# A change to a kernel

A Trainium2 kernel in Tile for eight cores. Each change is traced through the code before it is run; then its result is given, and at the end why.

## The inputs

From the reference program:

~~~python
D_MODEL = 1024
BATCH = 1
SEQ = 512
DEPTH = 1
GRID_W = 64
CTX_LEN = 256
N_MOD = 6
NORM_EPS = 1e-6
FOURIER_GROUPS = 4
FOURIER_GROUP_DIM = 64
FOURIER_WIDTH = FOURIER_GROUPS * FOURIER_GROUP_DIM
DIFF_HEADS = 6
DIFF_HEAD_DIM = 64
DIFF_VALUE_DIM = 2 * DIFF_HEAD_DIM
DIFF_QK_WIDTH = DIFF_HEADS * 2 * DIFF_HEAD_DIM
DIFF_V_WIDTH = DIFF_HEADS * DIFF_VALUE_DIM
IN_WIDTH = FOURIER_WIDTH + 2 * DIFF_QK_WIDTH + DIFF_V_WIDTH
MIX_WIDTH = FOURIER_WIDTH + DIFF_V_WIDTH
QUERY_BLOCK = 128
ROPE_BASE = 10000.0
ROPE_AXIS_DIM = DIFF_HEAD_DIM // 2
N_EXPERTS = 64
TOP_K = 8
N_EXPERT_GROUPS = 8
TOP_K_GROUPS = 4
D_EXPERT = 256
ROUTED_SCALE = 2.5
EXPERT_BLOCK = 128
kernel_name = "hybrid_fourier_diffattn_moe_dit"
_drawn_inputs = setup_float32
def setup_float32(seed: int = 0) -> dict:
    key = jax.random.key(0)
    ks = jax.random.split(key, 26)
    def nrm(k, shape, scale):
        return jax.random.normal(k, shape, jnp.float32) * scale
    def gain(k, shape):
        return 1.0 + 0.1 * jax.random.normal(k, shape, jnp.float32)
    d = D_MODEL
    return {
        "x": nrm(ks[0], (BATCH, SEQ, d), 1.0),
        "c": nrm(ks[1], (BATCH, d), 1.0),
        "ctx": nrm(ks[2], (BATCH, CTX_LEN, d), 1.0),
        "c_ctx": nrm(ks[3], (d,), 1.0),
        "w_mod": nrm(ks[4], (DEPTH, d, N_MOD * d), d ** -0.5),
        "b_mod": nrm(ks[5], (DEPTH, N_MOD * d), 0.02),
        "g_attn_pre": gain(ks[6], (DEPTH, d)),
        "g_attn_post": gain(ks[7], (DEPTH, d)),
        "w_in": nrm(ks[8], (DEPTH, d, IN_WIDTH), d ** -0.5),
        "w_fourier": nrm(ks[9], (DEPTH, FOURIER_GROUPS, FOURIER_GROUP_DIM, FOURIER_GROUP_DIM), FOURIER_GROUP_DIM ** -0.5),
        "lambda_q1": nrm(ks[10], (DEPTH, DIFF_HEAD_DIM), 0.1),
        "lambda_k1": nrm(ks[11], (DEPTH, DIFF_HEAD_DIM), 0.1),
        "lambda_q2": nrm(ks[12], (DEPTH, DIFF_HEAD_DIM), 0.1),
        "lambda_k2": nrm(ks[13], (DEPTH, DIFF_HEAD_DIM), 0.1),
        "g_subln": gain(ks[14], (DEPTH, DIFF_VALUE_DIM)),
        "w_out": nrm(ks[15], (DEPTH, MIX_WIDTH, d), MIX_WIDTH ** -0.5),
        "g_ffn_pre": gain(ks[16], (DEPTH, d)),
        "g_ffn_post": gain(ks[17], (DEPTH, d)),
        "w_router": nrm(ks[18], (DEPTH, d, N_EXPERTS), d ** -0.5),
        "router_bias": nrm(ks[19], (DEPTH, N_EXPERTS), 0.01),
        "w_gate": nrm(ks[20], (DEPTH, N_EXPERTS, d, D_EXPERT), d ** -0.5),
        "w_up": nrm(ks[21], (DEPTH, N_EXPERTS, d, D_EXPERT), d ** -0.5),
        "w_down": nrm(ks[22], (DEPTH, N_EXPERTS, D_EXPERT, d), D_EXPERT ** -0.5),
        "ws_gate": nrm(ks[23], (DEPTH, d, D_EXPERT), d ** -0.5),
        "ws_up": nrm(ks[24], (DEPTH, d, D_EXPERT), d ** -0.5),
        "ws_down": nrm(ks[25], (DEPTH, D_EXPERT, d), D_EXPERT ** -0.5),
    }
def setup_float32(seed=0):
    import zlib
    import numpy as np
    out = dict(_drawn_inputs(seed))
    spreads = {}
    factors = {}
    for name, (base, spread) in spreads.items():
        noise = np.random.default_rng([zlib.crc32(name.encode()), seed]).standard_normal(out[name].shape)
        drawn = base * np.exp(spread * noise) if base else spread * noise
        out[name] = jnp.asarray(drawn.astype(out[name].dtype))
    for name, factor in factors.items():
        out[name] = (out[name] * factor).astype(out[name].dtype)
    return out
def setup_inputs():
    return {k: jnp.asarray(v).astype(jnp.bfloat16) for k, v in setup_float32(0).items()}
~~~

## The kernel

This version passes the check below. Parts that the changes do not touch are left out, as marked.

~~~python
import numpy as np
from concourse import bass, mybir
F32 = mybir.dt.float32
F16 = mybir.dt.float16
BF = mybir.dt.bfloat16
AL = mybir.AluOpType
AF = mybir.ActivationFunctionType
AX = mybir.AxisListType
ALL = ("core_a", "core_b", "hbm")
G8 = [list(range(8))]
EPS = 1e-6
X = 3
TIERS = (3, 8, 24)
XT = 24
NB = 8 + X
def input_shard_spec():
    return {
        "c": (None, ALL),
        "c_ctx": (ALL,),
        "w_mod": (None, ALL, None),
        "x": (None, ALL, None),
        "ctx": (None, ALL, None),
    }
def _tables():
# ... lines 25 to 32 left out
    row, col = np.repeat(np.arange(8), 64), np.tile(np.arange(64), 8)
# ... lines 34 to 64 left out
def kernel(tc, ins, outs):
# ... lines 66 to 78 left out
    ds = bass.ds
    def mm(o, l, r, start, stop):
        return nc.tensor.matmul(o, l, r, start=start, stop=stop, skip_group_check=True)
    from contextlib import ExitStack
    with ExitStack() as es:
        P = es.enter_context(tc.sbuf_pool(name="keep", bufs=1))
        mrecv = P.tile([128, 8, 32], F32, name="mrecv")
        mrecv2 = P.tile([128, 8, 32], F32, name="mrecv2")
        xrecv = P.tile([128, 8, 64], F16, name="xrecv")
        hall = nc.dram_tensor("hall", [640, 1088], BF)
        wall = P.tile([64, 8, 64], F16, name="wall")
        yrecv = P.tile([128, 2, 8, 512], BF, name="yrecv")
        yd = [nc.dram_tensor(f"yd{i}", [640, 1024], BF) for i in range(2)]
        orecv = P.tile([128, 8, 512], BF, name="orecv")
        wg = P.tile([128, 8, 2, 8, 256], BF, name="wg")
# ... lines 94 to 99 left out
        def bcast(dst, src, i, **kw):
            inc = cc.remote_dma_broadcast_einops(dst, src, remote_sem=sem[i], **kw)
            cc.wait_inc(sem[i], inc, acquire=[dst])
        es1 = ExitStack()
        S1 = es1.enter_context(tc.sbuf_pool(name="s1", bufs=1))
        wd = P.tile([128, 8, 2, 1024], BF, name="wd")
        over2 = wd[:].rearrange("p e f d -> p (e f d)")
        cT = P.tile([128, 2], BF, name="cT")
        wmod = over2[:, 0:6144]
        xo = over[0:96, 4608:5632]
        consts = S1.tile([128, 1280], F16, name="consts")
# ... lines 111 to 114 left out
        vr = S1.tile([81, 128], BF, name="vr")
        lamt = S1.tile([128, 4, 64], BF, name="lamt")
        wi = over2[:, 6144:10240].rearrange("p (i k c) -> p i k c", i=4, k=8)
        rank = S1.tile([128, 2], F32, name="rank")
        wf = S1.tile([64, 2, 64], BF, name="wf")
        cs64 = S1.tile([64, 128], F16, name="cs64")
        dft = over[:, 12288:16384].bitcast(F16).rearrange("p (c t n) -> p c t n", c=2, t=4)
        wr = P.tile([128, 8, 64], BF, name="wr")
        rb = P.tile([64, 64], BF, name="rb")
        esel = P.tile([64, 8, 128], F16, name="esel")
        wo = S1.tile([128, 8, 1024], BF, name="wo")
        last, depth = [], [4]
        def bulk(o, i):
            d = nc.sync.dma_start(out=o, in_=i)
            if len(last) >= 4:
                tc.add_manual_dep(d.ins, last[-depth[0]].ins.name, mybir.DependencyInfo(
                    mybir.DependencyClass.Sync, mybir.DependencyReason.DATA), reason="pace bulk loads")
            last.append(d)
            return d
        def small(o, i):
            nc.gpsimd.dma_start(out=o, in_=i)
# ... lines 136 to 146 left out
        kc = P.tile([128, 196], F16, name="kc")
# ... lines 148 to 150 left out
        ones = P.tile([128, 128], BF, name="ones")
        nc.gpsimd.memset(ones[:], 1.0)
        identb = P.tile([128, 128], BF, name="identb")
        nc.vector.tensor_copy(identb[:], ident)
        four = over[:, 5632:6144].bitcast(F16)
        b2 = S1.tile([128, 256], F16, name="b2")
        epst = P.tile([128, 1], F32, name="epst")
        nc.gpsimd.memset(epst[:], EPS)
        nc.scalar.preload_act_table_set("natural_log_exp_and_others")
        def after(d, p, sync=True):
            tc.add_manual_dep(d.ins, p.ins.name, mybir.DependencyInfo(
                mybir.DependencyClass.Sync if sync else mybir.DependencyClass.NoSync, mybir.DependencyReason.DATA), reason="order")
        def table(name, prior):
            after(nc.scalar.preload_act_table_set(name), prior, False)
        def sigm(dst, src):
            e_ = nc.scalar.activation(dst, src, AF.Exp, scale=-1.0)
            nc.vector.tensor_scalar(dst, dst, 1.0e30, 1.0, AL.min, AL.add)
            nc.vector.reciprocal(dst, dst)
            return e_
        def powm(dst, src, mean_n):
            nc.scalar.activation(dst, src, AF.Ln, scale=1.0 / mean_n, bias=epst[:])
            nc.scalar.activation(dst, dst, AF.Exp, scale=-0.5)
        modx = P.tile([128, 48], F32, name="modx")
        modc = P.tile([128, 16], F32, name="modc")
        vcol = P.tile([128, 81], F32, name="vcol")
        ax = P.tile([128, 8], F32, name="ax")
        ac = P.tile([128, 8], F32, name="ac")
        gm2 = P.tile([128, 8], F32, name="gm2")
        a2 = P.tile([128, 8], F32, name="a2")
        gm5 = P.tile([128, 8], F32, name="gm5")
        gsub = P.tile([128, 1], F32, name="gsub")
        xT = P.tile([128, 8, 64], F32, name="xT")
        lam = P.tile([128, 1], F32, name="lam")
        gmb = P.tile([128, 512], F16, name="gmb")
        x1t = P.tile([128, 512], F16, name="x1t")
        sel64 = P.tile([128, 128], F32, name="sel64")
        send = S1.tile([128, 512], F16, name="send")
        with tc.psum_pool(name="ps1", bufs=1) as PS, tc.sbuf_pool(name="w1", bufs=1) as W:
            th = W.tile([128, 2], F32, name="th")
            sigm(th[:], cT[:])
            sl16 = P.tile([128, 2], F16, name="sl16")
            nc.vector.tensor_tensor(sl16[:], th[:], cT[:], AL.mult)
            pm = PS.tile([128, 512], F32, name="pm", tag="m", bufs=2)
            for j in range(16):
                mm(pm[:, 2 * j:2 * j + 2], wmod[:, j * 128:(j + 1) * 128], sl16[:], True, True)
            msend = S1.tile([128, 32], F32, name="msend")
# ... lines 197 to 210 left out
            ss = W.tile([96, 1], F32, name="ss")
            nc.scalar.activation(xn[:], xo[:], AF.Square, accum_out=ss[:])
            rs = W.tile([96, 1], F32, name="rs")
# ... lines 214 to 216 left out
            pt = PS.tile([128, 8, 128], F16, name="pt", tag="t", bufs=1)
            for k in range(8):
                nc.tensor.transpose(pt[:, k, 0:96], xn[:, k * 128:(k + 1) * 128], ident[0:96, 0:96])
            hs = W.tile([128, 8, 96], F16, name="hs")
# ... lines 221 to 233 left out
            def load_wg(t, e):
                for i, nm in enumerate(["w_gate", "w_up"]):
                    for h in range(2):
                        bulk(t[:, e, i, 4 * h:4 * h + 4], ins[nm][0, ds(pid + e * 8, 1), 512 * h:512 * h + 512, :].rearrange("a (k p) f -> p (a k) f", p=128))
            def load_wd(t, e):
                for h in range(2):
                    bulk(t[:, e, h], ins["w_down"][0, ds(pid + e * 8, 1), 128 * h:128 * h + 128, :].rearrange("a p d -> p (a d)"))
            for e in range(4):
                load_wg(wg, e)
            wselt = P.tile([128, 8, 64], F16, name="wselt")
            nc.sync.dma_start(out=wselt[:].rearrange("p j e -> p (j e)"), in_=d_wsel[ds(pid, 1), :].rearrange("a c -> (a c)").partition_broadcast(128))
            bcast(hT, hs[:], 12, repeat="R p k t -> S p R k t")
            iotaX = P.tile([64, XT], F32, name="iotaX")
            nc.gpsimd.iota(iotaX[:], [[1, XT]], base=0, channel_multiplier=0, allow_small_or_imprecise_dtypes=True)
            slotp = P.tile([128, 8 + XT], F32, name="slotp")
            nc.gpsimd.iota(slotp[:, 0:8], [[0, 8]], base=1, channel_multiplier=1, allow_small_or_imprecise_dtypes=True)
            nc.gpsimd.iota(slotp[:, 8:8 + XT], [[128, XT]], base=129, channel_multiplier=1, allow_small_or_imprecise_dtypes=True)
            prow = P.tile([128, 1], F32, name="prow")
            nc.gpsimd.iota(prow[:], [[0, 1]], base=0, channel_multiplier=1, allow_small_or_imprecise_dtypes=True)
            zero = P.tile([128, 1088], BF, name="zero")
# ... lines 254 to 263 left out
            pv = PS.tile([128, 1024], BF, name="pv", tag="m", bufs=2)
            nc.tensor.transpose(pv[:, 0:81], vr[:], identb[0:81, 0:81])
            nc.vector.tensor_copy(vcol[:], pv[:, 0:81])
            pxo = PS.tile([128, 8, 128], BF, name="pxo", tag="t", bufs=1)
# ... lines 268 to 270 left out
            wrm = PS.tile([128, 1024], F32, name="wrm", tag="s", bufs=2)
            for k in range(16):
                mm(wrm[:, 0:512], ident, hs[:].rearrange("p k t -> p (k t)")[:, 0:512], True, True)
            ms = W.tile([128, 16, 2], F32, name="ms")
# ... lines 275 to 286 left out
            def hx(k):
                return hT[:, :, k, 0:64]
            def p8(t):
                return t.rearrange("p (r t) -> p r t", r=8)
            KT = over2[:, 10240:11008].bitcast(F16)
            QT = over2[:, 11008:11520].bitcast(F16)
            V = over2[:, 11520:12288].bitcast(F16).rearrange("p (a d) -> p a d", a=6)
            for wi_i, dst in ((0, QT), (1, KT)):
                pq = PS.tile([128, 512], F32, name="pq", tag="m", bufs=2)
                for k in range(8):
                    mm(p8(pq[:]), wi[:, wi_i, k, :], hx(k), k == 0, k == 7)
                qs = W.tile([128, 512], F16, name="qs")
                nc.scalar.activation(qs[:], pq[:], AF.Copy, scale=0.125 if wi_i == 0 else 1.0)
                pp = PS.tile([128, 1024], F32, name="pp", tag="s", bufs=2)
                mm(pp[:, 0:512], perm, qs[:], True, True)
                t1 = W.tile([128, 512], F16, name="t1")
                nc.vector.tensor_tensor(t1[:], qs[:], cosT, AL.mult)
                t2 = W.tile([128, 512], F16, name="t2")
                nc.vector.tensor_tensor(t2[:], pp[:, 0:512], sinT, AL.mult)
                rp_ = nc.vector.tensor_tensor(dst[:, 0:512], t1[:], t2[:], AL.add)
            lp = W.tile([128, 2, 64], F32, name="lp")
            lp_ = nc.gpsimd.tensor_tensor(lp[:], lamt[:, 0:4:2, :], lamt[:, 1:4:2, :], AL.mult)
            ls = W.tile([128, 2], F32, name="ls")
            for m in range(2):
                nc.scalar.activation(lp[:, m], lp[:, m], AF.Copy, accum_out=ls[:, m:m + 1])
            le = W.tile([128, 2], F32, name="le")
            nc.scalar.activation(le[:], ls[:], AF.Exp)
            lm = W.tile([128, 1], F32, name="lm")
# ... lines 315 to 318 left out
            pk = PS.tile([128, 512], F32, name="pk", tag="m", bufs=2)
# ... lines 320 to 322 left out
            po = PS.tile([128, 512], F32, name="po", tag="po", bufs=1)
            def scores(qb):
                l = W.tile([128, 2], F32, name="l", bufs=2)
                pes = []
                for m in range(2):
                    ps = PS.tile([128, 1024], F32, name="ps", tag="s", bufs=2)
# ... lines 329 to 331 left out
                    nb = W.tile([128, 1], F32, name=f"nb{m}", bufs=2)
# ... lines 333 to 337 left out
            def combine(qb, pes, l):
                rl = W.tile([128, 2], F32, name="rl", bufs=2)
                nc.vector.reciprocal(rl[:], l[:])
                dg = W.tile([128, 2, 128], F16, name="dgA", bufs=2)
                nc.vector.tensor_scalar(dg[:, 0], ident, rl[:, 0:1], None, AL.mult)
                nc.vector.tensor_scalar(dg[:, 1], ident, rl[:, 1:2], lam[:], AL.mult, AL.mult)
                pA = PS.tile([128, 4, 128], F32, name="pA", tag="t", bufs=1)
                pB = PS.tile([128, 4, 128], F32, name="pB", tag="m", bufs=2)
# ... lines 346 to 349 left out
                AT = W.tile([128, 6, 128], F16, name="AT", bufs=2)
                nc.scalar.copy(AT[:, 0:4], pA[:])
                nc.vector.tensor_copy(AT[:, 4:6], pB[:, 0:2])
                return AT
            def values(qb, AT):
                for kt in range(6):
                    mm(po[:, qb * 128:(qb + 1) * 128], V[:, kt, :], AT[:, kt, :], kt == 0, kt == 5)
            VT = W.tile([128, 768], F16, name="VT")
            for lo, n, t0 in ((0, 512, 0), (512, 256, 64)):
                pvv = PS.tile([128, 512], F32, name="pvv", tag="m", bufs=2)
                for k in range(8):
                    mm(p8(pvv[:, 0:n]), wi[:, 2, k, :], hT[:, :, k, t0:t0 + n // 8], k == 0, k == 7)
                nc.scalar.copy(VT[:, lo:lo + n], pvv[:, 0:n])
            pb = PS.tile([128, 512], F32, name="pb", tag="m", bufs=2)
            for g in range(2):
                for cs in range(2):
                    mm(pb[64 * g:64 * g + 64, cs * 64:cs * 64 + 64], cs64[:, cs * 64:cs * 64 + 64], wf[:, g, :], True, True)
            for g in range(2):
                for cs in range(2):
# ... lines 369 to 373 left out
            ptv = PS.tile([128, 8, 128], F16, name="ptv", tag="t", bufs=1)
            for t in range(6):
                nc.tensor.transpose(ptv[:, t, :], VT[:, t * 128:(t + 1) * 128], ident)
            nc.vector.tensor_copy(V, ptv[:, 0:6])
            pf = PS.tile([128, 512], F32, name="pf", tag="m", bufs=2)
            for k in range(8):
                mm(p8(pf[:]), wi[:, 3, k, :], hx(k), k == 0, k == 7)
            fT = W.tile([128, 512], F16, name="fT")
# ... lines 382 to 384 left out
            Gt = W.tile([128, 4, 256], F16, name="Gt")
            for h in range(2):
                pg_ = PS.tile([128, 2, 256], F32, name="pg_", tag="m", bufs=2)
                for t in range(2):
                    mm(pg_[:, t, :], fT[:, (2 * h + t) * 128:(2 * h + t + 1) * 128], b2[:], True, True)
                nc.scalar.copy(Gt[:, 2 * h:2 * h + 2, :], pg_[:])
            sc_[2] = scores(2)
            cb_[1] = combine(1, *sc_[1])
            values(0, cb_[0])
            pfo = PS.tile([128, 512], F32, name="pfo", tag="m", bufs=2)
            for cs in range(2):
                for t in range(4):
                    mm(pfo[:], Gt[:, t, cs * 128:(cs + 1) * 128], dft[:, cs, t, :], cs == 0 and t == 0, cs == 1 and t == 3)
            nc.vector.tensor_scalar(four[:], pfo[:], rank[:, 1:2], None, AL.mult)
            pm2 = PS.tile([128, 512], F32, name="pm2", tag="m", bufs=2)
            for j in range(32):
                mm(pm2[:, j:j + 1], wmod[:, (16 + j) * 128:(17 + j) * 128], sl16[:, 0:1], True, True)
            msend2 = P.tile([128, 32], F32, name="msend2")
            nc.vector.tensor_copy(msend2[:], pm2[:, 0:32])
            bcast(mrecv2[:], msend2[:], 2, repeat="R p f -> S p R f")
            ms2 = W.tile([128, 32], F32, name="ms2")
            nc.vector.reduce_sum(ms2[:], mrecv2[:].rearrange("p r f -> p f r"), axis=AX.X)
            nc.vector.tensor_tensor(modx[:, 16:48], ms2[:], vcol[:, 16:48], AL.add)
            nc.vector.tensor_tensor(gm2[:], modx[:, 16:24], vcol[:, 56:64], AL.mult)
            nc.vector.scalar_tensor_tensor(a2[:], modx[:, 32:40], 1.0, vcol[:, 64:72], AL.add, AL.mult)
            nc.vector.tensor_tensor(gm5[:], modx[:, 40:48], vcol[:, 72:80], AL.mult)
            s64_ = nc.gpsimd.tensor_copy(sel64[:], kc[:, 0:128])
            dg = W.tile([128, 8, 128], F16, name="dg")
            dg_ = nc.gpsimd.tensor_tensor(dg[:], ident.unsqueeze(1).to_broadcast([128, 8, 128]), gm5[:].unsqueeze(2).to_broadcast([128, 8, 128]), AL.mult)
            after(s64_, dg_, False)
            onef = W.tile([128, 64], F16, name="onef")
# ... lines 416 to 421 left out
            for e in (3, 4, 0, 1, 2):
                if e == 1:
                    gate2 = len(last)
                load_wd(wd, e)
            sq = W.tile([128, 512], BF, name="sq")
            pss = PS.tile([128, 1024], F32, name="pss", tag="s", bufs=2)
            rso = W.tile([128, 512], F32, name="rso")
            mix = W.tile([128, 512], F16, name="mix")
            sends = []
            def subln(h):
                hs_l = slice(h * 256, h * 256 + 256)
                nc.scalar.activation(sq[:, hs_l], po[:, hs_l], AF.Square)
                mm(pss[:, hs_l], ones[:], sq[:, hs_l], True, True)
                powm(rso[:, hs_l], pss[:, hs_l], 128.0)
                nc.vector.scalar_tensor_tensor(mix[:, hs_l], po[:, hs_l], gsub[:], rso[:, hs_l], AL.mult, AL.mult)
                sends.append(nc.vector.tensor_tensor(send[:, hs_l], mix[:, hs_l], four[:, hs_l], AL.add))
            subln(0)
            values(3, cb_[3])
# ... lines 440 to 442 left out
            wrm2 = PS.tile([128, 1024], F32, name="wrm2", tag="s", bufs=2)
            for k in range(7):
                mm(wrm2[:, 0:512], ones[:], sq[:], True, True)
            py = PS.tile([128, 8, 64], F32, name="py", tag="m", bufs=2)
            for j in range(8):
                for r in range(8):
                    mm(py[:, j, :], wo[:, r, j * 128:(j + 1) * 128], xrecv[:, r, :], r == 0, r == 7)
            def colb(v):
                return v.unsqueeze(2).to_broadcast([128, 8, 64])
            def rowb(v):
                return v.unsqueeze(1).to_broadcast([128, 8, 64])
            def rstd64(src):
                sqq = W.tile([128, 8, 64], BF, name="sqq")
                nc.scalar.activation(sqq[:], src, AF.Square)
                pr = PS.tile([128, 64], F32, name="pr", tag="s", bufs=2)
                for j in range(8):
                    mm(pr[:], ones[:], sqq[:, j, :], j == 0, j == 7)
                r_ = W.tile([128, 64], F32, name="r_")
                powm(r_[:], pr[:], 1024.0)
                return r_
            r1 = rstd64(py[:])
            x1 = P.tile([128, 8, 64], F32, name="x1")
            u1 = W.tile([128, 8, 64], F32, name="u1")
            nc.vector.tensor_tensor(u1[:], py[:], colb(gm2[:]), AL.mult)
            nc.vector.tensor_tensor(u1[:], u1[:], rowb(r1[:]), AL.mult)
            nc.vector.tensor_tensor(x1[:], u1[:], xT[:], AL.add)
            r2 = rstd64(x1[:])
            u2 = W.tile([128, 8, 64], F32, name="u2")
            nc.vector.tensor_tensor(u2[:], x1[:], colb(a2[:]), AL.mult)
            nc.vector.tensor_tensor(u2[:], u2[:], rowb(r2[:]), AL.mult)
            h2 = P.tile([128, 8, 64], F16, name="h2")
            nc.vector.tensor_tensor(h2[:], u2[:], colb(modx[:, 24:32]), AL.add)
            pl = PS.tile([64, 64], F32, name="pl", tag="m", bufs=2)
            for j in range(8):
                mm(pl[:], h2[:, j, :], wr[:, j, :], j == 0, j == 7)
            h2b = P.tile([128, 8, 64], BF, name="h2b")
            nc.scalar.copy(h2b[:], h2[:])
            pht = PS.tile([64, 8, 128], BF, name="pht", tag="t", bufs=1)
            for j in range(8):
                nc.tensor.transpose(pht[:, j, :], h2b[:, j, :], identb[:])
            htok = P.tile([64, 1024], BF, name="htok")
            nc.scalar.copy(htok[:], pht[:].rearrange("p j d -> p (j d)"))
            bcast(hall[0:512, 0:1024].rearrange("(r p) f -> p r f", r=8), htok[:], 3, repeat="R p f -> S p R f")
            sc = W.tile([64, 64], F32, name="sc")
            sigr = sigm(sc[:], pl[:])
            sel = W.tile([64, 8, 8], F32, name="sel")
            nc.vector.tensor_tensor(sel[:].rearrange("p g e -> p (g e)"), sc[:], rb[:], AL.add)
            g8 = W.tile([64, 8, 8], F32, name="g8")
            for g in range(8):
                nc.vector.max(g8[:, g, :], sel[:, g, :])
            NEG = -1.0e30
            gsx = W.tile([64, 12], F32, name="gsx")
            nc.vector.memset(gsx[:], NEG)
            nc.vector.tensor_tensor(gsx[:, 0:8], g8[:, :, 0], g8[:, :, 1], AL.add)
            t8 = W.tile([64, 8], F32, name="t8")
            nc.vector.max(t8[:], gsx[:, 0:8])
            nc.vector.memset(t8[:, 4:8], NEG)
            grep = W.tile([64, 12], F32, name="grep")
            nc.vector.match_replace(grep[:], t8[:], gsx[:], -3.0e30)
            gpen = W.tile([64, 8], F32, name="gpen")
            nc.vector.tensor_scalar(gpen[:], grep[:, 0:8], -2.0e30, NEG, AL.is_gt, AL.mult)
            msel = W.tile([64, 8, 8], F32, name="msel")
            nc.vector.tensor_tensor(msel[:], sel[:], gpen[:].unsqueeze(2).to_broadcast([64, 8, 8]), AL.add)
            mflat = msel[:].rearrange("p g e -> p (g e)")
            e8 = W.tile([64, 8], F32, name="e8")
            nc.vector.max(e8[:], mflat)
            rep = W.tile([64, 64], F32, name="rep")
            nc.vector.match_replace(rep[:], e8[:], mflat, -3.0e30)
            wsum = W.tile([64, 1], F32, name="wsum")
            wts = W.tile([64, 64], F32, name="wts")
            nc.vector.tensor_scalar(rep[:], rep[:], -2.0e30, None, AL.is_lt)
            nc.vector.scalar_tensor_tensor(wts[:], rep[:], 1.0, sc[:], AL.mult, AL.mult, accum_out=wsum[:])
            nc.vector.tensor_scalar(wsum[:], wsum[:], 1e-20, None, AL.add)
            rws = W.tile([64, 1], F32, name="rws")
            nc.vector.reciprocal(rws[:], wsum[:])
            w16 = w16p = P.tile([64, 64], F16, name="w16")
            nc.vector.tensor_scalar(w16[:], wts[:], rws[:], 2.5, AL.mult, AL.mult)
            pwt = PS.tile([64, 64], F16, name="pwt", tag="s", bufs=2)
            nc.tensor.transpose(pwt[:], w16[:], ident[0:64, 0:64])
            wT = P.tile([64, 64], F16, name="wT")
            after(last[gate2], nc.vector.tensor_copy(wT[:], pwt[:]))
            bcast(wall[:], wT[:], 4, repeat="R e t -> S e R t")
            bcast(hall[0:512, 1024:1088].rearrange("(r p) f -> p r f", r=8), w16p[:].bitcast(BF), 9, repeat="R p f -> S p R f")
            x1h = W.tile([128, 8, 64], F16, name="x1h")
            nc.gpsimd.tensor_copy(x1h[:], x1[:])
            for t_, what in ((gmb, 0), (x1t, 1)):
                pgm = PS.tile([128, 512], F32, name="pgm", tag="m", bufs=2)
                for j in range(8):
                    o = pgm[64 * (j // 4):64 * (j // 4) + 64, (j % 4) * 128:(j % 4) * 128 + 128]
                    if what == 0:
                        mm(o, onef[:], dg[:, j, :], True, True)
                    else:
                        mm(o, x1h[:, j, :], ident, True, True)
                nc.scalar.copy(t_[:], pgm[:])
        es1.close()
        S2 = es.enter_context(tc.sbuf_pool(name="s2", bufs=1, reuse_waits="tile"))
        gate3 = len(last)
        depth[0] = 2
        load_wd(wd, 5)
        for e in (4, 5, 7):
            load_wg(wg, e)
        wsg = S2.tile([128, 2, 8, 256], BF, name="wsg")
        wsd = S2.tile([128, 2, 1024], BF, name="wsd")
        for i, nm in enumerate(["ws_gate", "ws_up"]):
            for h in range(2):
                bulk(wsg[:, i, 4 * h:4 * h + 4], ins[nm][0, 512 * h:512 * h + 512].rearrange("(k p) f -> p k f", p=128))
        for h in range(2):
            bulk(wsd[:, h, :], ins["ws_down"][0, 128 * h:128 * h + 128, :])
        PE = mybir.EngineType.PE
        T = nc.tensor
        wflat = wall[:].rearrange("e r t -> e (r t)")
        row = S2.tile([1, 8 + XT + 8], mybir.dt.int32, name="row")
        RX, RT = 8, 8 + XT
        esel8 = esel[:, :, 0]
        shs = S2.tile([128, 512], F16, name="shs")
        def load(a, n, lo, hi, why):
            return nc.values_load_multi_w_load_instructions(row[0:1, a:a + n], engines=(PE,), min_val=lo, max_val=hi, skip_runtime_bounds_check_because=why)[1]
        def tables(lo, hi, W, PS):
            n = hi - lo
            nc.vector.tensor_copy(Ex[:, lo:hi], oh16[:, lo:hi].unsqueeze(2).to_broadcast([64, n, 128]))
            for c in range(lo, hi, 8):
                w_ = min(8, hi - c)
                pwx = PS.tile([128, 512], F32, name="pwx", tag="d", bufs=2)
                Exd = W.tile([64, 8, 64], F16, name="Exd", bufs=1)
                nc.vector.tensor_tensor(Exd[:, 0:w_], oh16[:, c:c + w_].unsqueeze(2).to_broadcast([64, w_, 64]), identb[0:64, 0:64].unsqueeze(1).to_broadcast([64, w_, 64]), AL.mult)
                mm(pwx[:, 0:64 * w_], ones[0:64, :], Exd[:, 0:w_].rearrange("k x e -> k (x e)"), True, True)
                nc.scalar.copy(wselx[:, c:c + w_].rearrange("p x e -> p (x e)"), pwx[:, 0:64 * w_])
        gath, done = [], []
        def find(b, W, PS):
            pbc = PS.tile([128, 512], F32, name="pbc", tag="b", bufs=3)
            mm(pbc[:], esel[:, b, :] if b < 8 else Ex[:, b - 8, :], cum[:], True, True)
            jk = W.tile([128, 512], BF, name=f"jk{b % 2}", bufs=1)
            cnt = W.tile([128, 1], F32, name="cnt")
            if b % 2:
                nc.vector.tensor_scalar(jk[:], pbc[:], slotp[:, b:b + 1], 0.0, AL.is_lt, AL.add, accum_out=cnt[:])
            else:
                sgn = W.tile([128, 1], F32, name="sgn")
                nc.scalar.activation(jk[:], pbc[:], AF.Sign, bias=slotn[:, b:b + 1], accum_out=sgn[:])
                c_ = nc.gpsimd.tensor_scalar(cnt[:], sgn[:], -0.5, 256.0, AL.mult, AL.add)
                if gath:
                    after(c_, gath[-1], False)
            V_ = nc.vector if b % 2 else nc.gpsimd
            pad = W.tile([128, 1], F32, name="pad")
            V_.tensor_scalar(pad[:], cnt[:], 512.0, prow[:], AL.is_ge, AL.mult)
            idx = W.tile([128, 1], mybir.dt.uint32, name="idx", bufs=NB)
            done[:] = [V_.tensor_scalar(idx[:], cnt[:], pad[:], None, AL.add)]
            ht = W.tile([128, 1088], BF, name="ht", bufs=8)
            gath[:] = [nc.gpsimd.indirect_dma_start(out=ht[:], out_offset=None, in_=hall[:, :], in_offset=bass.IndirectOffsetOnAxis(ap=idx[:, 0:1], axis=0))]
            return ht, idx
        def block(b, m, W, PS, ex, acc, pgu):
            ht, idx = m
            pt = PS.tile([128, 8, 128], BF, name="pt", tag="b", bufs=3)
            for k in range(8):
                nc.tensor.transpose(pt[:, k, :], ht[:, k * 128:(k + 1) * 128], identb[:])
            hG = W.tile([128, 8, 128], BF, name="hG", bufs=2)
            nc.vector.tensor_copy(hG[:, 0:4], pt[:, 0:4])
            nc.scalar.copy(hG[:, 4:8], pt[:, 4:8])
            jw = W.tile([128, 64], F16, name="jw", bufs=1)
            ws_ = W.tile([128, 1], F32, name="ws_", bufs=4)
            nc.vector.scalar_tensor_tensor(jw[:], ht[:, 1024:1088].bitcast(F16), 1.0, wselt[:, b, :] if b < 8 else wselx[:, b - 8, :], AL.mult, AL.mult, accum_out=ws_[:])
            yield
            pgb = pgu[b % 2]
            g_, u_ = pgb[:, 0], pgb[:, 1]
            sg = W.tile([128, 2, 128], BF, name="sg")
            at = W.tile([128, 2, 128], BF, name="at")
            if ex is None:
                r = T.shape_register(b)
                for i in range(2):
                    for f in range(2):
                        for k in range(8):
                            mm(pgb[:, i, f, :].shape_from_register(r), wg[:, b, i, k, f * 128:f * 128 + 128],
                               hG[:, k, :].shape_from_register(r), k == 0, k == 7)
                nc.scalar.activation(sg[:], g_, AF.Silu)
                nc.vector.tensor_tensor(at[:], sg[:], u_, AL.mult)
                yield
            else:
                for k in range(8):
                    mm(pgb[:].rearrange("p i f m -> p i (f m)"), hG[:, k, :],
                       wg[:, ds(ex, 1), :, k, :].rearrange("p a i m -> p (a i) m"), k == 0, k == 7)
                nc.scalar.activation(sg[:], g_, AF.Silu)
                am = W.tile([128, 2, 128], BF, name="am")
                nc.vector.tensor_tensor(am[:], sg[:], u_, AL.mult)
                yield
                pt2 = PS.tile([128, 8, 128], BF, name="pt2", tag="b", bufs=3)
                for f in range(2):
                    nc.tensor.transpose(pt2[:, f, :], am[:, f, :], identb[:])
                nc.vector.tensor_copy(at[:], pt2[:, 0:2, :])
            outS = W.tile([128, 1024], BF, name="outS", bufs=3)
            for h in range(2):
                pd = PS.tile([128, 512], F32, name="pd", tag="d", bufs=2)
                hs = slice(h * 512, h * 512 + 512)
                for f in range(2):
                    rw = wd[:, b, f, hs] if ex is None else wd[:, ds(ex, 1), f, hs].rearrange("p a c -> p (a c)")
                    mm(pd[:], at[:, f, :], rw, f == 0, f == 1)
                if h:
                    nc.scalar.activation(outS[:, hs], pd[:], AF.Copy, scale=ws_[:])
                else:
                    nc.vector.tensor_scalar(outS[:, hs], pd[:], ws_[:], None, AL.mult)
            nc.gpsimd.indirect_dma_start(out=yd[acc][:, :], out_offset=bass.IndirectOffsetOnAxis(ap=idx[:, 0:1], axis=0), in_=outS[:], in_offset=None, compute_op=AL.add)
        def exchange(i):
            for h in range(2):
                bcast(yrecv[64 * h:64 * h + 64, i], yd[i][0:512, h * 512:(h + 1) * 512].rearrange("(s p) f -> p s f", s=8), (5, 7, 10, 11)[2 * i + h], rearrange="R p S f -> S p R f")
        def run(blocks, late=None, more=None):
            n, t = len(blocks), 0
            while t < n + 2:
                if t == 4 and late:
                    blocks = blocks + more(late())
                    n = len(blocks)
                for i in (t, t - 1, t - 2):
                    if 0 <= i < n:
                        next(blocks[i], None)
                t += 1
        ENG = mybir.EngineType
        with tc.psum_pool(name="psm", bufs=1) as PS, tc.sbuf_pool(name="wm", bufs=2) as W:
            pgu = [PS.tile([128, 2, 2, 128], F32, name=f"pgu{i}") for i in range(2)]
            pg = [t[:, 0] for t in pgu]
            pu = [t[:, 1] for t in pgu]
            for i in range(2):
                nc.vector.memset(pgu[i][:], 0.0)
            slotn = S2.tile([128, 8 + XT], F32, name="slotn")
            nc.gpsimd.tensor_scalar(slotn[:, 0:8], slotp[:, 0:8], -1.0, 0.5, AL.mult, AL.add)
            own = W.tile([64, 2], F16, name="own", bufs=1)
            own32 = W.tile([64, 1], F32, name="own32", bufs=1)
            nc.vector.reduce_sum(own32[:], esel8, axis=AX.X)
            nc.vector.tensor_copy(own[:, 0:1], own32[:])
            nc.vector.tensor_tensor(own[:, 1:2], own32[:], kc[0:64, 192:193], AL.mult)
            table("silu_and_others", sigr)
            mask = W.tile([64, 512], F16, name="mask", bufs=1)
            nc.vector.tensor_scalar(mask[:], wflat, 0.0, None, AL.is_gt)
            cum = S2.tile([64, 512], F16, name="cum")
            nc.vector.tensor_tensor_scan(cum[:], mask[:], mask[:], 0.0, AL.add, AL.max)
            n16 = cum[:, 511:512]
            pr8 = PS.tile([128, 128], F32, name="pr8")
            mm(pr8[0:1, 8:16], n16, esel8, True, True)
            nc.vector.tensor_scalar(row[:, 0:8], pr8[0:1, 8:16], 128.0, 1.0, AL.min, AL.max)
            Ex = S2.tile([64, XT, 128], F16, name="Ex")
            wselx = S2.tile([128, XT, 64], F16, name="wselx")
            oh16 = S2.tile([64, XT], F16, name="oh16")
            def choose():
                qq = W.tile([64, 3], F32, name="qq", bufs=1)
                q32 = W.tile([64, 1], F32, name="q32", bufs=1)
                q_ = nc.vector.tensor_scalar(qq[:], kc[0:64, 193:196], n16, 0.0, AL.is_lt, AL.add, accum_out=q32[:])
                after(q_, done[0], False)
                q16 = W.tile([64, 1], F16, name="q16", bufs=1)
                nc.vector.tensor_copy(q16[:], q32[:])
                mm(pr8[0:64, 0:1], kc[0:64, 128:192], q16[:], True, True)
                cst = W.tile([64, 2], F32, name="cst", bufs=1)
                nc.vector.tensor_copy(cst[:, 0:1], pr8[0:64, 0:1])
                nc.vector.tensor_tensor(cst[:, 1:2], cst[:, 0:1], q32[:], AL.add)
                c16 = W.tile([64, 1], F16, name="c16", bufs=1)
                nc.vector.tensor_copy(c16[:], cst[:, 0:1])
                cB = W.tile([64, 128], F16, name="cB", bufs=1)
                nc.vector.tensor_copy(cB[:], c16[:].to_broadcast([64, 128]))
                oh = W.tile([64, XT], F32, name="oh", bufs=1)
                nc.vector.tensor_scalar(oh[:], iotaX[:], cst[:, 1:2], own32[:], AL.is_lt, AL.mult)
                nc.vector.scalar_tensor_tensor(oh16[:], iotaX[:], cst[:, 0:1], oh[:], AL.is_ge, AL.mult)
                tables(0, X, W, PS)
                mm(pr8[0:1, 64:64 + XT], own[:, 1:2], oh16[:], True, True)
                mm(pr8[0:1, 32:33], q16[:], own[:, 0:1], True, True)
                mm(pr8[:, 96:96 + XT], cB[:], oh16[:], True, True)
                nc.vector.tensor_copy(row[:, RX:RX + XT], pr8[0:1, 64:64 + XT])
                nc.vector.tensor_copy(row[:, RT:RT + 1], pr8[0:1, 32:33])
                nc.vector.scalar_tensor_tensor(slotp[:, 8:8 + XT], pr8[:, 96:96 + XT], -128.0, slotp[:, 8:8 + XT], AL.mult, AL.add)
                nc.vector.tensor_scalar(slotn[:, 8:], slotp[:, 8:], -1.0, 0.5, AL.mult, AL.add)
            meta = []
            for b in range(8):
                meta.append(find(b, W, PS))
                if b == 0:
                    after(last[gate3], done[0])
                if b == 3:
                    choose()
            def extras():
                meta.extend([find(b, W, PS) for b in range(8, NB)])
                return load(RX, X, 0, 7, "a local expert number, or 0 where unused")
            vN = load(0, 8, 1, 128, "clamped to 1..128 above")
            for e in range(8):
                T.move_shape([T.shape_register(e)], [[(1, vN[e])]])
            run([block(b, meta[b], W, PS, None, b % 2, pgu) for b in range(8)], extras,
                lambda vX: [block(b, meta[b], W, PS, vX[b - 8], b % 2, pgu) for b in range(8, NB)])
            exchange(1)
            pss = pgu[0][:, :, :, 0:64]
            for i in range(2):
                for f in range(2):
                    for k in range(8):
                        mm(pss[:, i, f], wsg[:, i, k, f * 128:(f + 1) * 128], h2b[:, k, :], k == 0, k == 7)
            ssg = W.tile([128, 2, 64], F32, name="ssg", bufs=1)
            nc.scalar.activation(ssg[:], pss[:, 0], AF.Silu)
            sact = W.tile([128, 2, 64], BF, name="sact", bufs=1)
            nc.vector.tensor_tensor(sact[:], ssg[:], pss[:, 1], AL.mult)
            pfs = PS.tile([128, 512], F32, name="pfs", tag="d", bufs=2)
            for h in range(2):
                for f in range(2):
                    mm(pfs[64 * h:64 * h + 64, :], sact[:, f, :], wsd[:, f, h * 512:(h + 1) * 512], f == 0, f == 1)
            shc = nc.scalar.copy(shs[:], pfs[:])
        S_all = nc.values_load(row[0:1, RT:RT + 1], min_val=0, max_val=24, skip_runtime_bounds_check_because="at most three further blocks for each of eight experts")
        def tier(lo, hi):
            gath.clear()
            with tc.psum_pool(name=f"pst{lo}", bufs=1) as PS, tc.sbuf_pool(name=f"wt{lo}", bufs=2) as W:
                pgx = [PS.tile([128, 2, 2, 128], F32, name=f"pgv{i}") for i in range(2)]
                tables(lo, hi, W, PS)
                vY = load(RX + lo, hi - lo, 0, 7, "a local expert number, or 0 where unused")
                for x in range(lo, hi):
                    run([block(8 + x, find(8 + x, W, PS), W, PS, vY[x - lo], 0, pgx)])
        with tc.If(S_all > TIERS[0]):
            tier(TIERS[0], TIERS[1])
            with tc.If(S_all > TIERS[1]):
                tier(TIERS[1], TIERS[2])
        with tc.psum_pool(name="ps3", bufs=1) as PS, tc.sbuf_pool(name="w3", bufs=2) as W:
            exchange(0)
            pf = PS.tile([128, 512], F32, name="pf")
            pw = PS.tile([128, 512], F32, name="pw")
            first = mm(pf[:], identb[:], shs[:], True, False)
            after(nc.scalar.preload_act_table_set("natural_log_exp_and_others"), first)
            for i in (1, 0):
                for k in range(5 if i else 0):
                    mm(pw[:], identb[:], shs[:], True, True)
                for r in range(8):
                    mm(pf[:], identb[:], yrecv[:, i, r, :], False, i == 0 and r == 7)
            jks = W.tile([128, 512], BF, name="jks", bufs=1)
            ssq = W.tile([128, 1], F32, name="ssq", bufs=1)
            nc.scalar.activation(jks[:], pf[:], AF.Square, accum_out=ssq[:])
            u = W.tile([128, 512], F32, name="u", bufs=1)
            nc.vector.tensor_tensor(u[:], pf[:], gmb[:], AL.mult)
            pr = PS.tile([128, 8], F32, name="pr")
            mm(pr[:, 0:1], sel64[:], ssq[:], True, True)
            r3 = W.tile([128, 1], F32, name="r3")
            powm(r3[:], pr[:, 0:1], 1024.0)
            osend = P.tile([128, 512], BF, name="osend")
            nc.vector.scalar_tensor_tensor(osend[:], u[:], r3[:], x1t[:], AL.mult, AL.add)
            for h in range(2):
                hp = slice(64 * h, 64 * h + 64)
                bcast(orecv[hp], osend[hp], (6, 13)[h], repeat="R p f -> S p R f")
            for h in range(2):
                nc.sync.dma_start(out=out[0][:, h * 512:h * 512 + 512].rearrange("(r p) f -> p r f", p=64), in_=orecv[64 * h:64 * h + 64])
~~~

## The check

Each version is built for the chip and then run in the instruction-level simulator with its race detector on. The run must end, and the outputs must be finite and agree with the reference within bounds. A version can fail by a data race, a semaphore race, a deadlock, NaN or inf, wrong values, a read of memory that it has not written, or a refusal by the build. The simulator fills memory that was never written with NaN and refuses most reads of bytes that still belong to an earlier tile. Tile gives a tile its slot at its first write; tiles of one tag take their slots in the order in which the code first writes them, while other ready work may be reordered; a deadlock over slots is found when the kernel is built. The race detector takes semaphore waits and drains, with what follows from them, as order. Queue order serves between TensorE's matmuls and transposes, except in the row-tile case below; on another engine it does not order a compute instruction's write after an earlier compute instruction's read, whatever the distance. It also counts as data races, when nothing orders them, two engines on one PSUM bank and 32-partition quadrant, reads included; two matmuls from different row tiles of one tiling mode into one bank and quadrant; and two Pool instructions in which different Q7 cores both read or both write the same 16 partitions, the cores being counted from each operand's start partition. A wait on an engine's compute instruction covers its earlier compute instructions. Most reads of SBUF or PSUM bytes last written under another tensor's name are refused, padding included.

## Change 1, to the kernel above

~~~diff
--- before.py
+++ after.py
@@ -551,12 +551,15 @@
         PE = mybir.EngineType.PE
         T = nc.tensor
         wflat = wall[:].rearrange("e r t -> e (r t)")
-        row = S2.tile([1, 8 + XT + 8], mybir.dt.int32, name="row")
-        RX, RT = 8, 8 + XT
+        row = S2.tile([1, 8 + 2 * XT + 8], mybir.dt.int32, name="row")
+        RX, RT, RN = 8, 8 + XT, 16 + XT
         esel8 = esel[:, :, 0]
         shs = S2.tile([128, 512], F16, name="shs")
         def load(a, n, lo, hi, why):
             return nc.values_load_multi_w_load_instructions(row[0:1, a:a + n], engines=(PE,), min_val=lo, max_val=hi, skip_runtime_bounds_check_because=why)[1]
+        def shape(a, counts):
+            for i, v in enumerate(counts):
+                T.move_shape([T.shape_register(a + i)], [[(1, v)]])
         def tables(lo, hi, W, PS):
             n = hi - lo
             nc.vector.tensor_copy(Ex[:, lo:hi], oh16[:, lo:hi].unsqueeze(2).to_broadcast([64, n, 128]))
@@ -591,9 +594,10 @@
             return ht, idx
         def block(b, m, W, PS, ex, acc, pgu):
             ht, idx = m
+            r = T.shape_register(min(b, NB))
             pt = PS.tile([128, 8, 128], BF, name="pt", tag="b", bufs=3)
             for k in range(8):
-                nc.tensor.transpose(pt[:, k, :], ht[:, k * 128:(k + 1) * 128], identb[:])
+                nc.tensor.matmul(pt[:, k, :].shape_from_register(r), ht[:, k * 128:(k + 1) * 128], identb[:].shape_from_register(r), start=True, stop=True, is_transpose=True, skip_group_check=True)
             hG = W.tile([128, 8, 128], BF, name="hG", bufs=2)
             nc.vector.tensor_copy(hG[:, 0:4], pt[:, 0:4])
             nc.scalar.copy(hG[:, 4:8], pt[:, 4:8])
@@ -605,28 +609,15 @@
             g_, u_ = pgb[:, 0], pgb[:, 1]
             sg = W.tile([128, 2, 128], BF, name="sg")
             at = W.tile([128, 2, 128], BF, name="at")
-            if ex is None:
-                r = T.shape_register(b)
-                for i in range(2):
-                    for f in range(2):
-                        for k in range(8):
-                            mm(pgb[:, i, f, :].shape_from_register(r), wg[:, b, i, k, f * 128:f * 128 + 128],
-                               hG[:, k, :].shape_from_register(r), k == 0, k == 7)
-                nc.scalar.activation(sg[:], g_, AF.Silu)
-                nc.vector.tensor_tensor(at[:], sg[:], u_, AL.mult)
-                yield
-            else:
-                for k in range(8):
-                    mm(pgb[:].rearrange("p i f m -> p i (f m)"), hG[:, k, :],
-                       wg[:, ds(ex, 1), :, k, :].rearrange("p a i m -> p (a i) m"), k == 0, k == 7)
-                nc.scalar.activation(sg[:], g_, AF.Silu)
-                am = W.tile([128, 2, 128], BF, name="am")
-                nc.vector.tensor_tensor(am[:], sg[:], u_, AL.mult)
-                yield
-                pt2 = PS.tile([128, 8, 128], BF, name="pt2", tag="b", bufs=3)
+            for i in range(2):
                 for f in range(2):
-                    nc.tensor.transpose(pt2[:, f, :], am[:, f, :], identb[:])
-                nc.vector.tensor_copy(at[:], pt2[:, 0:2, :])
+                    for k in range(8):
+                        fs = slice(f * 128, f * 128 + 128)
+                        w_ = wg[:, b, i, k, fs] if ex is None else wg[:, ds(ex, 1), i, k, fs].rearrange("p a f -> p (a f)")
+                        mm(pgb[:, i, f, :].shape_from_register(r), w_, hG[:, k, :].shape_from_register(r), k == 0, k == 7)
+            nc.scalar.activation(sg[:], g_, AF.Silu)
+            nc.vector.tensor_tensor(at[:], sg[:], u_, AL.mult)
+            yield
             outS = W.tile([128, 1024], BF, name="outS", bufs=3)
             for h in range(2):
                 pd = PS.tile([128, 512], F32, name="pd", tag="d", bufs=2)
@@ -698,11 +689,15 @@
                 nc.vector.scalar_tensor_tensor(oh16[:], iotaX[:], cst[:, 0:1], oh[:], AL.is_ge, AL.mult)
                 tables(0, X, W, PS)
                 mm(pr8[0:1, 64:64 + XT], own[:, 1:2], oh16[:], True, True)
-                mm(pr8[0:1, 32:33], q16[:], own[:, 0:1], True, True)
+                mm(pr8[0:1, 60:61], q16[:], own[:, 0:1], True, True)
+                mm(pr8[0:1, 32:32 + XT], n16, oh16[:], True, True)
                 mm(pr8[:, 96:96 + XT], cB[:], oh16[:], True, True)
                 nc.vector.tensor_copy(row[:, RX:RX + XT], pr8[0:1, 64:64 + XT])
-                nc.vector.tensor_copy(row[:, RT:RT + 1], pr8[0:1, 32:33])
+                nc.vector.tensor_copy(row[:, RT:RT + 1], pr8[0:1, 60:61])
                 nc.vector.scalar_tensor_tensor(slotp[:, 8:8 + XT], pr8[:, 96:96 + XT], -128.0, slotp[:, 8:8 + XT], AL.mult, AL.add)
+                left = W.tile([1, XT], F32, name="left", bufs=1)
+                nc.vector.scalar_tensor_tensor(left[:], pr8[0:1, 32:32 + XT], 1.0, slotp[0:1, 8:8 + XT], AL.add, AL.subtract)
+                nc.vector.tensor_scalar(row[:, RN:RN + XT], left[:], 1.0, 128.0, AL.max, AL.min)
                 nc.vector.tensor_scalar(slotn[:, 8:], slotp[:, 8:], -1.0, 0.5, AL.mult, AL.add)
             meta = []
             for b in range(8):
@@ -713,10 +708,11 @@
                     choose()
             def extras():
                 meta.extend([find(b, W, PS) for b in range(8, NB)])
-                return load(RX, X, 0, 7, "a local expert number, or 0 where unused")
+                vX = load(RX, X, 0, 7, "a local expert number, or 0 where unused")
+                shape(8, load(RN, X, 1, 128, "clamped to 1..128 above"))
+                return vX
             vN = load(0, 8, 1, 128, "clamped to 1..128 above")
-            for e in range(8):
-                T.move_shape([T.shape_register(e)], [[(1, vN[e])]])
+            shape(0, vN)
             run([block(b, meta[b], W, PS, None, b % 2, pgu) for b in range(8)], extras,
                 lambda vX: [block(b, meta[b], W, PS, vX[b - 8], b % 2, pgu) for b in range(8, NB)])
             exchange(1)
@@ -741,7 +737,9 @@
                 pgx = [PS.tile([128, 2, 2, 128], F32, name=f"pgv{i}") for i in range(2)]
                 tables(lo, hi, W, PS)
                 vY = load(RX + lo, hi - lo, 0, 7, "a local expert number, or 0 where unused")
+                vM = load(RN + lo, hi - lo, 1, 128, "clamped to 1..128 above")
                 for x in range(lo, hi):
+                    shape(NB, vM[x - lo:x - lo + 1])
                     run([block(8 + x, find(8 + x, W, PS), W, PS, vY[x - lo], 0, pgx)])
         with tc.If(S_all > TIERS[0]):
             tier(TIERS[0], TIERS[1])
~~~

### Trace

1. The diff, hunk by hunk.
 - `row` grows from 40 to 64 int32. `RN = 40` joins `RX = 8` and `RT = 32`. A helper `shape` moves counts into TensorE shape registers.
 - In `block`, `r = T.shape_register(min(b, NB))` is taken for every block. The eight transposes into `pt` (tag "b", 3 slots, PSUM) become matmuls with `is_transpose=True`; output and moving operand both take their column count from `r`.
 - The static-width branch for `ex` goes: `am`, `pt2` and its copy vanish. All blocks use the register-shaped gate/up matmuls into `pgb`, with `wg` stationary, register-indexed for extras.
 - In `choose`, the total moves from `pr8` column 32 to 60. A new matmul fills `pr8[0:1, 32:56]`, a new tile `left` is made, and `row[RN:RN+24]` is written.
 - `extras` loads counts at `RN` and sets registers 8 to 10; `shape(0, vN)` replaces the loop.
 - `tier` loads counts `vM` and sets register 11 before each block.

2. Does `row` overlap anywhere? Columns 0:8 hold the counts, 8:32 the expert numbers (`RX`), 32 the total (`RT`), and 40:64 the new counts. The end is 64 = 8 + 48 + 8. Growth is 96 bytes per partition, and `left` adds 96 more in `W`. The ranges are disjoint.

3. Does `pr8` still fit? It is [128, 128] F32, 512 bytes in one bank. On partition 0 the uses are 8:16, 0 (the `cst` product), 32:56, 60, 64:88 and 96:120. The old total at 32 would have collided with 32:56, and the move to 60 clears that. Every matmul there has start and stop true and accumulates nothing, so clearing `has_written` loses no sum. The vector readers of the bank carry Tile's waits against TensorE, as the tile is one tensor.

4. Is the count arithmetic right? `n16` is [64, 1] and `oh16` [64, 24], so the product is the token count n of the expert owning extra block x. `slotp[0, 8+x]` begins as 129 + 128x and has 128 times the expert's starting extra index subtracted by the line directly before. For an expert with n = 150 and first extra x = 0: 150 + 1 - 129 = 22, and tokens 129 to 150 are 22. An unused x gives n = 0 and a negative number, clamped to 1. The largest value is clamped to 128. The operands of `left` are one PSUM tensor and one SBUF tensor, both on partition 0, which is legal for VectorE. Values hold.

5. Are registers set before use? `block` is a generator, so `r` and its eight transposing matmuls are traced at the first `next`, and the gate/up matmuls at a later one. `shape(0, vN)` runs before `run`. For blocks 8 to 10, `late()` runs at t = 4 and sets 8, 9, 10 before the blocks are built. In a tier, `min(8 + x, 11)` is 11 for x from 3 up, and `shape(NB, ...)` precedes each `run`. How many such registers exist, and how many value registers a 16-block tier may hold, the Trainium skill does not say; no printed line shows a refusal.

6. Is the stationary operand for extras sound? `wg[:, ds(ex, 1), i, k, fs]` is [128, 1, 128], rearranged to [128, 128]. The output is then [f, token], as in the main blocks, which is what `at` needs as the stationary operand of the down product. Removing `pt2` and its transpose is therefore consistent.

7. Are the transpose operands consistent? The stationary is `ht[:, k*128:(k+1)*128]` (token, feature) and the moving operand is `identb` limited to its first r columns. The product is feature by token for tokens 0 to r-1, in `pt[:, k, 0:r]`. An odd r writes a zero half-word after the last element, inside the same k segment since 128 is even. The token columns needed are the right ones.

8. What do columns r to 127 of `pt` hold when the copies run? The readers are unchanged: `nc.vector.tensor_copy(hG[:, 0:4], pt[:, 0:4])` and `nc.scalar.copy(hG[:, 4:8], pt[:, 4:8])`. Both read all 128 columns of each k. In the old code eight full transposes wrote all 2 KiB; now each writes r columns.
 Take block 0 with r = 64, which is a mean load: 512 tokens × 8 choices / 64 experts. Bytes 0 to 127 of each 256-byte segment are written, and bytes 128 to 255 are not.
 Nothing else fills them: no memset of `pt` is printed between its `tile` call and the copies.

9. Who owned those bytes before? Tag "b" has three slots shared with `pbc`. `meta` calls `find` eight times before any block is traced, and each `pbc` matmul writes [128, 512] F32, a whole bank. Tiles of one tag are first written in code order, so b = 0 to 7 cover all three slots with `pbc`. The first `pt` takes a slot whose bytes were last written under `pbc`'s name. Its columns from r on still carry that earlier tile's data, and the two copies read them. That is a refused read. The skill's PSUM page says that a first-matmul clear touches only bits and leaves unwritten bytes readable, so no hardware effect cleans them.

10. Could every r be 128 and hide this? The registers come from `tensor_scalar(row[:, 0:8], ..., 128.0, 1.0, AL.min, AL.max)` on the routed counts. With 4096 assignments over 64 experts, having all 64 reach 128 is impossible, since that needs 8192. At least one main block on some core has r of at most 126, since 64 times 127 is 8128, so the fault is certain. For the main blocks the reads of `pgb` columns past r are covered by `nc.vector.memset(pgu[i][:], 0.0)`; `pt` has no counterpart.

11. Does `hG` add a second fault? Its consumers use `hG[:, k, :].shape_from_register(r)`, so only the good columns reach the products. The stale columns would do no numeric harm; the copy itself is what trips.

12. What of `tier`? `pgx` is allocated without a memset, and its blocks now write only r columns where the old extras wrote all of the bank. `nc.scalar.activation(sg[:], g_, AF.Silu)` reads 128 columns. The same kind of fault waits there, but only when `S_all` exceeds 3, and after the main blocks.

13. Weighing. The counts, `pr8` columns, register order and operand layout hold. The partial `pt` write followed by full-width copies is met at the first main block with fewer than 127 tokens, on every schedule. The tier fault is conditional and later. The forecast is a refused read of bytes still belonging to an earlier tile. The remaining doubt is a build refusal over register-shaped transposes or register supply, which no printed line settles.

Verdict before the run: it reads memory that it has not written, or goes out of bounds (chance of passing: 6 in 100).

### Result

The version read memory that it had not written, or went out of bounds.

~~~text
concourse.bass_interp.WorkerFailure: Worker process crashed during simulation: 1 (exit code 1), 2 (exit code 1), 3 (exit code 1), 4 (exit code 1), 6 (exit code 1), 7 (exit code 1), 8 (exit code 1)
Worker 1 raised RuntimeError: Attempt to read data for psum tensor pt_1167 (id: 59) accessed memory that's potentially conflicting with
- pbc_1098 (line 575, id: 57)
(The other workers' errors are in this exception's `raised`, and on stderr.)
~~~

## Trying a fix

Steps 8 and 9 found it: `pt_1167` (id 59) is read past its register-shaped columns, where `pbc_1098` (id 57, line 575) owned the bytes. Full transposes supply them for the unchanged full copies. Step 12's unfilled `pgx` gets the memset that `pgu` has.

~~~diff
--- before.py
+++ after.py
@@ -598,5 +598,5 @@
             pt = PS.tile([128, 8, 128], BF, name="pt", tag="b", bufs=3)
             for k in range(8):
-                nc.tensor.matmul(pt[:, k, :].shape_from_register(r), ht[:, k * 128:(k + 1) * 128], identb[:].shape_from_register(r), start=True, stop=True, is_transpose=True, skip_group_check=True)
+                nc.tensor.transpose(pt[:, k, :], ht[:, k * 128:(k + 1) * 128], identb[:])
             hG = W.tile([128, 8, 128], BF, name="hG", bufs=2)
             nc.vector.tensor_copy(hG[:, 0:4], pt[:, 0:4])
@@ -736,4 +736,6 @@
             with tc.psum_pool(name=f"pst{lo}", bufs=1) as PS, tc.sbuf_pool(name=f"wt{lo}", bufs=2) as W:
                 pgx = [PS.tile([128, 2, 2, 128], F32, name=f"pgv{i}") for i in range(2)]
+                for i in range(2):
+                    nc.vector.memset(pgx[i][:], 0.0)
                 tables(lo, hi, W, PS)
                 vY = load(RX + lo, hi - lo, 0, 7, "a local expert number, or 0 where unused")
~~~

Eight full transposes write the whole bank of `pt`, so both copies read only its own bytes. The gate and up products stay register-shaped for every block, over banks that a memset has filled in both the main pool and the tiers. No tile is added. The remaining risk is hidden: rewriting shape register 11 between tier blocks, or a race around the dynamic `wg` weights. Both seem less likely than a pass. Chance of passing: 83 in 100.

The patched version passed the check.

The run confirms that the failing version's refused read is gone; the patched version was not run on a chip. The patch cures the fault: full transposes now write under `pt`'s name all that the two copies read. It gives up the register-shaped transposes; the register-shaped gate and up products stay, and `am` and `pt2` stay removed. The memset of `pgx` was not tested alone, and no message shows that a tier ran.

## Why change 1 failed

The rule comes from the stated check: most reads of bytes that still belong to an earlier tile are refused, and the two copies' reads are among them. Before the change, eight full-width `nc.tensor.transpose` calls covered every column that the copies read.

On a chip (not run) the stale columns would be harmless by the code: the products take `hG[:, k, :].shape_from_register(r)`, so those columns never stream. Only the checker objects.

The trace in hindsight. Steps 8 to 10 decided it, and they hold.

Step 12 points at a second fault, `pgx` partly written in `tier`. The patched version covers it with `nc.vector.memset(pgx[i][:], 0.0)`. No run shows the failing version reaching it.

The doubt in steps 5 and 13 about a build refusal is settled for the failing version, which reached simulation with its register-shaped transposes. The patched version drops those transposes and keeps the shape registers for the gate and up products. Steps 8 and 9 rested on no left-out lines; the counts in step 10 are picked with `esel` and the starting extra index in step 4 is computed with `kc`, and the values of both are in lines left out.

To carry over. When a matmul or transpose into a rotating PSUM tile is narrowed to a register-held width, check every later full-width read of that tile: the columns past the width keep the slot's previous owner unless something writes them under the new tile's name.
